# A change to a kernel

A Trainium2 kernel in raw Bass. Each change is traced through the code before it is run; then its result is given, and at the end why.

## The inputs

From the reference program:

~~~python
D_MODEL = 1024
BATCH = 1
SEQ = 1024
DEPTH = 2
DEC_BATCH = 8
DEC_SEQ = 8
PAST_LEN = 2048
PAGE_SIZE = 128
N_A = DEPTH // 2
N_B = DEPTH - N_A
D_RNN = D_MODEL
N_LRU_BLOCKS = 4
LRU_BW = D_RNN // N_LRU_BLOCKS
CONV_W = 4
C_GATE = 8.0
N_HEADS = 16
N_KV_HEADS = 4
HEAD_DIM = 64
GROUP = N_HEADS // N_KV_HEADS
WINDOW = 128
ATTN_BLOCK = WINDOW
N_BUCKETS = 32
MAX_DISTANCE = 128
D_FF = 3 * D_MODEL
FFN_CONV_W = 3
EPS = 1e-6
NEG_INF = -1e30
kernel_name = "yoco_rglru_swa_sink_convffn_step"
~~~

The reference program's inputs, by name, type and shape:

~~~text
x_prompt: float32 [1, 1024, 1024]
x_sample: float32 [8, 8, 1024]
state_lru_h: float32 [1, 8, 1024]
state_lru_conv: float32 [1, 8, 3, 1024]
state_ffn_conv: float32 [2, 8, 2, 3072]
cache_k_win: float32 [8, 128, 4, 64]
cache_v_win: float32 [8, 128, 4, 64]
a_norm: float32 [1, 1024]
a_w_in: float32 [1, 1024, 2048]
a_conv_w: float32 [1, 4, 1024]
a_conv_b: float32 [1, 1024]
a_gate_r_w: float32 [1, 4, 256, 256]
a_gate_r_b: float32 [1, 1024]
a_gate_i_w: float32 [1, 4, 256, 256]
a_gate_i_b: float32 [1, 1024]
a_lambda: float32 [1, 1024]
a_w_out: float32 [1, 1024, 1024]
kv_norm: float32 [1024]
w_kv: float32 [1024, 512]
b_kv: float32 [512]
k_norm: float32 [64]
b_norm: float32 [1, 1024]
w_q: float32 [1, 1024, 1024]
b_q: float32 [1, 1024]
q_norm: float32 [1, 64]
sinks: float32 [1, 16]
w_o: float32 [1, 1024, 1024]
b_o: float32 [1, 1024]
rel_bias: float32 [32, 16]
f_norm: float32 [2, 1024]
f_w_up: float32 [2, 1024, 6144]
f_conv_w: float32 [2, 3, 3072]
f_conv_b: float32 [2, 3072]
f_w_down: float32 [2, 3072, 1024]
~~~

## The kernel

This version passes the check below. Parts that the changes do not touch are left out, as marked.

~~~python
from contextlib import ExitStack
import numpy as np
import concourse.bass as bass
from concourse import mybir
P = 128
F32 = mybir.dt.float32
F32R = mybir.dt.float32r
ACT = mybir.ActivationFunctionType
ALU = mybir.AluOpType
AX_X = mybir.AxisListType.X
ds = bass.ds
D = 1024
SEQ = 1024
DEC_B = 8
DEC_T = 8
NS = DEC_B * DEC_T
T = SEQ + NS
KD = D // P
LRU_BLOCKS = 4
CONV_W = 4
# ... lines 21 to 25 left out
HD = 64
WIN = 128
# ... lines 28 to 38 left out
N_A = 0
N_OUT = N_A + 4 * LRU_BLOCKS
N_F0 = N_OUT + KD // 2
N_KV = N_F0 + NFB * (FB + KD // 2)
N_Q = N_KV + 2
N_O = N_Q + KD // 2
N_F1 = N_O + KD // 2
N_END = N_F1 + NFB * (FB + KD // 2)
(C_ANORM, C_CONVW, C_CONVB, C_RB, C_IB, C_LAM, C_KVN, C_BN, C_FN, C_BO, C_BQ, C_BKV, C_SCONV, C_SH) = \
# ... lines 48 to 51 left out
KB = WIN + 1
# ... lines 53 to 59 left out
        self.eng, self.sem, self.at = eng, sem, 0
    def mark(self, ins):
        ins.then_inc(self.sem, 1)
        self.at = self.at + 1
    def settle(self):
        self.eng.wait_ge(self.sem, self.at)
def wait(eng, sem, value):
    if not isinstance(value, int) or value > 0:
        eng.wait_ge(sem, value)
def build(nc, A):
    with ExitStack() as ctx:
        def sem(name):
            return ctx.enter_context(nc.semaphore(name))
        base = (nc.sbuf_base + 63) // 64 * 64
        top = [base]
        def at(name, shape, dt, offset):
            return nc.alloc_sbuf_tensor_at(name, shape, dt, offset=offset)
        def take(name, shape, dt):
            offset = top[0]
            top[0] += (int(np.prod(shape[1:])) * 4 + 31) // 32 * 32
            return at(name, shape, dt, offset)
# ... lines 81 to 83 left out
        reg_c = top[0]
        sc4 = take("sc4", [P, 4, T], F32R)
        reg_b = top[0]
        sb = take("sb", [P, 2 * FB, T], F32R)
        reg_end = top[0]
        raw = [take(f"raw{s}", [P, KD * P], F32) for s in range(2)]
        whi = [take(f"whi{s}", [P, KD * P], F32R) for s in range(2)]
        wlo = [take(f"wlo{s}", [P, KD * P], F32R) for s in range(2)]
        convin = take("convin", [P, 1120], F32)
        y = take("y", [P, T], F32)
        rstd = take("rstd", [P, T], F32)
# ... lines 95 to 98 left out
        fcol = take("fcol", [P, FT, NFROW], F32)
        fstash = take("fstash", [P, FT, 2 + 2 * DEC_B], F32)
        ident = take("ident", [P, P], F32)
        ones = take("ones", [P, P], F32)
        blockones = take("blockones", [P, P], F32)
        epst = take("epst", [P, 1], F32)
# ... lines 105 to 111 stand in the diff
        assert top[0] <= nc.sbuf_usable_end, top[0]
        def split_of(big):
            return ([big[:, k, :] for k in range(FB)] + [sc4[:, k, :] for k in range(2)],
                    [big[:, FB + k, :] for k in range(FB)] + [sc4[:, 2 + k, :] for k in range(2)])
        split_a, split_b = split_of(sa), split_of(sb)
# ... lines 117 to 122 stand in the diff
        qz = at("qz", [P, KD, T], F32, reg_a)
# ... lines 124 to 130 stand in the diff
        vp = at("vp", [P, NB - 1, 256], F32, top[0])
        ck = take("ck", [P, DEC_B, 256], F32)
        kct = take("kct", [P, 2, DEC_B * WIN], F32)
        cv = take("cv", [P, DEC_B, 256], F32)
        vnew = take("vnew", [DEC_T, DEC_B, 256], F32)
        pb = [take("pb0", [P, 4, 2 * WIN], F32), take("pb1", [P, 4, 2 * WIN], F32),
# ... lines 137 to 145 left out
        raw_ready = [sem(f"raw_ready{s}") for s in range(2)]
        hi_ready = [sem(f"hi_ready{s}") for s in range(2)]
        lo_ready = [sem(f"lo_ready{s}") for s in range(2)]
        bank_ready = [sem(f"bank_ready{b}") for b in range(6)]
        bank_free = [sem(f"bank_free{b}") for b in range(6)]
        rows_in = [sem(f"rows_in{i}") for i in range(9)]
# ... lines 152 to 170 left out
        kv_biased = sem("kv_biased")
        sp_exp = sem("sp_exp")
        sp_ready = sem("sp_ready")
        hist_ready = sem("hist_ready")
# ... lines 175 to 184 stand in the diff
        root_ready = sem("root_ready")
        scan_done = sem("scan_done")
        hlast_done = sem("hlast_done")
        z_ready = sem("z_ready")
        z_hi = sem("z_hi")
        z_lo = sem("z_lo")
        z_lo_pool = sem("z_lo_pool")
# ... lines 192 to 236 left out
        def chunk(c):
            return ds(CHUNKS[c][0], CHUNKS[c][1])
        def bank(b, c):
            return ps[:, b, 0:CHUNKS[c][1]]
        def sp_view(buf, hist):
            w = SEQ + hist
            return buf[:, 0:w], buf[:, w:w + DEC_B * (DEC_T + hist)].rearrange("p (b t) -> p b t", b=DEC_B)
        def gate_tiles(c, m):
# ... lines 245 to 252 stand in the diff
            return ap.rearrange("p (b t) -> p b t", b=DEC_B)
        def w_cols(w, col):
            return w.rearrange("(k p) n -> p k n", p=P)[:, :, ds(col, P)]
# ... lines 256 to 260 left out
        SET_BANK = [0, 1, 2, 3, 4, 5] + [0, 1, 2, 3, 4, 5] + [0, 1] + [2, 1, 4, 5, 2, 1] + [6, 7]
# ... lines 262 to 266 left out
        def lo_base(u):
            return 0 if u == 0 else 3 * KD + 3 * KD // 2 * (u - 1)
        def lo_base_pool(u):
# ... lines 270 to 275 stand in the diff
                return y[:, ds((i % 2) * 384, w)]
            return convin[:, ds(8 + (i % 2) * 384, w)]
        def root_buffer(i):
            return rstd if i >= 3 and i % 2 == 1 else convin
# ... lines 280 to 365 left out
        def _(eng):
            def token_rows(tt):
                if tt < 8:
                    src, dst = A["x_prompt"][0, tt * P:(tt + 1) * P, :], xrows[:, tt, :]
                else:
                    src, dst = A["x_sample"].rearrange("b t d -> (b t) d"), xrows[0:NS, 8, :]
                eng.dma_start(dst, src).then_inc(rows_in[tt], 16)
            def parameter_rows():
# ... lines 374 to 377 left out
                count = 0
# ... lines 379 to 382 left out
                for e in range(2):
                    for a in range(2):
                        dst = prow[14:15, a * 512:a * 512 + 512].rearrange("o (j e d) -> o j e d", j=4, e=2)[:, :, e, :]
                        eng.dma_start(dst, bq[:, a, e, :, :]).then_inc(prm_in, 16)
# ... lines 387 to 391 left out
                assert count == N_PRM, count
            def load(n, s, src, cols):
                if not isinstance(n, int):
                    n = eng.snap(eng.to_reg(n))
                    eng.wait_ge(rows_in[0], 16)
                wait(eng, lo_ready[s], n)
                eng.dma_start(raw[s][:, 0:cols].rearrange("p (k n) -> p k n", n=P), src).then_inc(raw_ready[s], 16)
# ... lines 399 to 415 stand in the diff
            conv_loads(0)
            for tt in range(6, 9):
                token_rows(tt)
            count = 0
            for layer in range(2):
                o = 20 * layer
                for r, src in ((0, A["f_conv_w"][layer]), (3, A["f_conv_b"][layer:layer + 1, :]),
# ... lines 423 to 434 left out
            with nc.allow_non_contiguous_dma(reason="a few single elements"):
                eng.dma_start(sinkb[:, :], bass.AP(A["sinks"].tensor, 0, [[0, P], [1, HEADS]])).then_inc(sink_in, 16)
# ... lines 437 to 532 left out
        def _(pe):
            pe.wait_ge(const_ready, 4)
            def set_up(first, end):
                for m in range(first, end):
# ... lines 537 to 552 left out
                    else:
                        _, tt, h = job
                        w = P if tt < 8 else NS
                        pe.wait_ge(rows_in[tt], 16)
                        for i in range(4):
                            k = 4 * h + i
# ... lines 559 to 572 stand in the diff
                last.then_inc(bank_ready[3 * s + c], 1)
            def unit(n, s, nk, m, before=None, stats_of=None):
                pe.wait_ge(hi_ready[s], n + 1)
                pe.wait_ge(lo_ready[s], n + 1)
                def stats_between(c, k):
                    if (c, k) == (1, nk - 2):
                        stats(stats_of, 0)
                for c in range(3):
                    piece(n, s, c, nk, m, before if stats_of is None else stats_between)
            def split_done(p, v=None):
                def before(c, k):
# ... lines 584 to 627 left out
            def normed(u):
                def before(c, k):
# ... lines 630 to 640 left out
            xc_split = ([xchi[:, k, :] for k in range(2)], [xclo[:, k, :] for k in range(2)])
            def lru_block(c, first=False):
                if first:
                    first_pair(0, split_a, 0, 0)
# ... lines 645 to 656 stand in the diff
            def z_split(base_count):
                def before(c, k):
# ... lines 659 to 676 stand in the diff
                            pe.matmul(out, whi[s][:, w], zlo, start=False, stop=False)
                            last = pe.matmul(out, wlo[s][:, w], zhi, start=False, stop=(k == KD - 1))
                        if ks[0] > 0:
                            last.then_inc(bank_ready[3 * s + c], 1)
            with pe.Fori(1, KD // 2 - 1) as i:
                for s in range(2):
                    unit(N_OUT + i, s, KD, split_a)
# ... lines 684 to 854 left out
            def values(p):
# ... lines 856 to 861 left out
                if b < NB:
                    for h in range(0 if b > 0 else 1, 2):
                        for e in range(2):
                            h0, col = HD * e, ds((2 * a + e) * HD, HD)
# ... lines 866 to 868 left out
                else:
                    pe.wait_ge(cache_gap, 2)
                    pe.wait_ge(vnew_in, 16 * DEC_B)
                    for r in range(DEC_B):
                        c0 = 32 * r
                        for new in range(2):
                            for e in range(2):
                                h0, col, pt = HD * e, ds((2 * a + e) * HD, HD), pt_buffer(2 * p + e)
# ... lines 877 to 884 left out
            for p in range(NPAIR):
                transposes(2 * p)
                if p >= 1:
                    values(p - 1)
                if p + 2 < NPAIR:
                    scores(p + 2)
# ... lines 891 to 897 stand in the diff
                    unit(N_O + i, s, KD, split_b)
            for s in range(2):
                unit(N_F1 - 1, s, KD, split_b, stats_of=3 if s == 1 else None)
            ffn(1, N_F1, split_a, sb, 2, 3)
# ... lines 902 to 904 left out
            for b in range(6):
                pe.wait_ge(bank_free[b], N_END)
# ... lines 907 to 916 left out
        def _(act):
            def set_up(first, end):
                for m in range(first, end, 2):
                    act.wait_ge(tr_ready, m + 1)
                    view, dst = job_out(setup[m], SET_BANK[m])
                    act.activation(dst, view, ACT.Copy).then_inc(tr_act, 1)
            def prep(n, s, cols, phase=""):
# ... lines 924 to 929 stand in the diff
            def square(v, k, c):
                act.wait_ge(sq_added, sq_base(v) + 3 * k + c - 2)
                act.activation(t1[:, chunk(c)], x[:, k, chunk(c)], ACT.Square).then_inc(sq_done, 1)
            def root(v, c):
                act.wait_ge(stat_ready, 3 * v + c + 1)
                act.activation(rstd[:, chunk(c)], bank(6 + c % 2, c), ACT.Sqrt, bias=epst[:, 0:1])\
                   .then_inc(stat_sqrt, 1)
            def norm_hi(u, v, chunks, m, between=None):
                for c in chunks:
                    for k in range(KD):
                        act.wait_ge(xn_mult, 24 * u + 8 * c + k + 1)
                        act.activation(m[0][k][:, chunk(c)], norm_buffer(u, 8 * c + k), ACT.Copy).then_inc(xn_hi, 1)
# ... lines 942 to 975 left out
            act.activation(spt[:, 1, :], spt[:, 0, :], ACT.Exp, scale=-1.0).then_inc(sp_exp, 1)
            def evac_conv(s, n, hist, convs, stashes):
                gp, gs = sp_view(convin, hist)
                wait(act, conv_done, convs)
                wait(act, stash_done, stashes)
                for c in range(3):
                    act.wait_ge(bank_ready[3 * s + c], n + 1)
                    lo, w = CHUNKS[c]
                    b = 3 * s + c
                    if c == 2:
                        act.activation(gs[:, :, hist:], requests(ps[:, b, SEQ - lo:w]), ACT.Copy)
                        w = SEQ - lo
                    act.activation(gp[:, hist + lo:hist + lo + w], ps[:, b, 0:w], ACT.Copy).then_inc(bank_free[b], 1)
            def lru_block(c, last):
# ... lines 990 to 1002 stand in the diff
                        apart()
# ... lines 1004 to 1037 stand in the diff
            lru_block(LRU_BLOCKS - 1, True)
            for k in range(KD - 2, KD):
                act.wait_ge(z_ready, k + 1)
                act.activation(split_a[0][k], z[:, k, :], ACT.Copy).then_inc(z_hi, 1)
            def squared(n, i, v, s, c):
                act.wait_ge(bank_free[3 * s + c], n + 1)
# ... lines 1044 to 1047 left out
            def residual(n, i, v, gain, big, last_cols, phase):
                for s in range(2):
                    for c in range(3):
                        squared(n, i, v, s, c)
                    kt = 2 * i + s
# ... lines 1053 to 1055 left out
            def last_residual(n, v, gain, m, last_cols, phase):
                i = KD // 2 - 1
                def highs(c):
                    for k in range(KD - 2, KD):
                        act.activation(m[0][k][:, chunk(c)], x[:, k, chunk(c)], ACT.Copy, scale=pcol[:, k, gain:gain + 1])\
                           .then_inc(xs_hi, 1)
# ... lines 1062 to 1245 left out
            for m in range(len(ends)):
                if m % 2 == 0:
                    act.wait_ge(tr_ready, NSET + m + 1)
                    view, dst = end_out(m)
                    act.activation(dst, view, ACT.Copy).then_inc(tr_act, 1)
            act.wait_ge(states_out, 16 * 8)
        @block.vector
        def _(dve):
# ... lines 1254 to 1260 left out
            def set_up(first, end):
                for m in range(first + 1, end, 2):
                    dve.wait_ge(tr_ready, m + 1)
                    view, dst = job_out(setup[m], SET_BANK[m])
                    dve.tensor_copy(dst, view).then_inc(tr_dve, 1)
            def prep(n, s, cols):
# ... lines 1267 to 1272 stand in the diff
            def norm(u, gain, v, chunks, m, between=None):
                if len(chunks) > 1:
                    for c in chunks:
# ... lines 1276 to 1303 left out
            def squares_in(c):
# ... lines 1305 to 1309 left out
                for k in range(SQ_ACT[c], KD):
                    seq.mark(dve.tensor_tensor(part if k > SQ_ACT[c] else total, x[:, k, chunk(c)], x[:, k, chunk(c)], ALU.mult))
                    seq.settle()
                    if k > SQ_ACT[c]:
                        ins = dve.tensor_tensor(total, total, part, ALU.add)
# ... lines 1315 to 1371 left out
            def conv(taps, hist, w, b, hists, free_banks, n, before):
                gp, gs = sp_view(convin, hist)
                before()
                for bk in free_banks:
                    dve.wait_ge(bank_free[bk], n + 1)
                dve.wait_ge(hist_ready, hists)
                yp, ys = y[:, 0:SEQ], requests(y[:, SEQ:T])
                for i in range(taps):
                    t = taps - 1 - i
                    for o, g, m in ((yp, gp[:, t:t + SEQ], "p"), (ys, gs[:, :, t:t + DEC_T], "s")):
                        if i == 0:
                            ins = dve.tensor_scalar(o, g, w(t), b, ALU.mult, ALU.add)
                        else:
                            ins = dve.scalar_tensor_tensor(o, g, w(t), o, ALU.mult, ALU.add)
                        if i < taps - 1:
                            seq.mark(ins)
                        else:
                            ins.then_inc(conv_done, 1)
                    if i < taps - 1:
                        seq.settle()
            def lru_block(c, last, start):
                seq.at = start
                for s in range(2):
# ... lines 1395 to 1440 stand in the diff
            lru_block(LRU_BLOCKS - 1, True, start + (LRU_BLOCKS - 1) * per)
# ... lines 1442 to 1449 stand in the diff
                dve.wait_ge(bank_ready[b], n + 1)
                xt = x[:, ds(2 * i + s, 1), chunk(c)].rearrange("p o t -> p (o t)")
                if bias_col is None:
                    ins = dve.tensor_tensor(xt, bank(b, c), xt, ALU.add)
                else:
                    ins = dve.scalar_tensor_tensor(xt, bank(b, c), pcol[:, ds(2 * i + s, 1), bias_col], xt,
                                                   ALU.add, ALU.add)
                ins.then_inc(bank_free[b], 1)
            def residual(n, i, next_cols, bias_col=None, last=False, low=None):
                for s in range(2):
# ... lines 1460 to 1463 left out
                    if low:
                        p, gain, big = low
                        kt = 2 * i + s
                        dve.wait_ge(bank_free[3 * s + 2], n + 1)
                        dve.wait_ge(xs_hi, xs_tiles(p) + kt + 1)
# ... lines 1469 to 1471 left out
            def last_residual(n, v, p, gain, m, next_cols, bias_col=None):
                i = KD // 2 - 1
                def lows(c):
                    for k in range(KD - 2, KD):
                        dve.wait_ge(xs_hi, xs_tiles(p) + FB + 2 * c + k - (KD - 2) + 1)
                        dve.wait_ge(bank_free[3 + c], n + 1)
                        dve.scalar_tensor_tensor(m[1][k][:, chunk(c)], x[:, k, chunk(c)], pcol[:, k, gain:gain + 1],
                                                 m[0][k][:, chunk(c)].bitcast(F32), ALU.mult, ALU.subtract)\
                           .then_inc(xs_lo, 1)
# ... lines 1481 to 1672 left out
            def take_out(p):
# ... lines 1674 to 1676 left out
                if b < NB:
                    dst = qz[:, 4 * a:4 * a + 4, b * WIN:(b + 1) * WIN]
                    dve.tensor_copy(dst, src.rearrange("p (j q) -> p j q", j=4)).then_inc(o_copied, 1)
                else:
                    dst = qz[:, 4 * a:4 * a + 4, SEQ:T].rearrange("p j (r t) -> p j r t", r=DEC_B)
                    dve.tensor_copy(dst, src[:, 0:32 * DEC_B].rearrange("p (r j t) -> p j r t", r=DEC_B, j=4))\
                       .then_inc(o_copied, 1)
            def request_queries(a):
                src = qz[:, 4 * a:4 * a + 4, SEQ:T].rearrange("p j (r t) -> p r j t", r=DEC_B)
                dst = convin[:, 256 * a:256 * a + 256].rearrange("p (r j t) -> p r j t", r=DEC_B, j=4)
# ... lines 1687 to 1694 left out
            def last_query_tile(i):
                t = 2 + KD - 1
                if i == 1:
                    seq.settle()
                    dve.scalar_tensor_tensor(qz[:, KD - 1, :], qz[:, KD - 1, :], qkn[:, 0:1], root_buffer(t)[:, 0:T],
                                             ALU.mult, ALU.mult).then_inc(hnorm, 1)
# ... lines 1701 to 1703 left out
            for n in range(NSTEP + 3):
# ... lines 1705 to 1709 left out
                    after_exp(n - 1)
                if n < 5:
                    last_query_tile(n)
                if 3 <= n < NSTEP + 3:
# ... lines 1714 to 1720 stand in the diff
            last_residual(N_F1 - 1, 3, 2, C_FN + 1, split_a, KD * P, bias_col=C_BO)
            ffn(1, N_F1)
            for m in range(len(ends)):
                if m % 2 == 1:
                    dve.wait_ge(tr_ready, NSET + m + 1)
                    view, dst = end_out(m)
                    dve.tensor_copy(dst, view).then_inc(tr_dve, 1)
        @block.gpsimd
        def _(pool):
# ... lines 1730 to 1734 left out
            def add(v, k, c):
                pool.wait_ge(sq_done, sq_base(v) + 3 * k + c + 1)
                pool.wait_ge(sq_added, sq_base(v) + 3 * k + c - 2)
                pool.tensor_tensor(t2[:, chunk(c)], t2[:, chunk(c)], t1[:, chunk(c)], ALU.add).then_inc(sq_added, 1)
# ... lines 1739 to 1758 left out
            for i, (c, k) in enumerate((c, k) for c in range(3) for k in range(SQ_ACT[c])):
# ... lines 1760 to 1763 left out
                else:
                    pool.wait_ge(sq_added, i)
                    pool.tensor_tensor(t2[:, chunk(c)], t2[:, chunk(c)], t, ALU.add).then_inc(sq_added, 1)
            pool.wait_ge(tr_act, n_set_act)
            pool.wait_ge(tr_dve, n_set_dve)
            def history(hist, src, convs, stashes):
                _, gs = sp_view(convin, hist)
                wait(pool, conv_done, convs)
                wait(pool, stash_done, stashes)
                pool.tensor_copy(gs[:, :, 0:hist], src.rearrange("p o (b w) -> p (o b) w", b=DEC_B))\
                    .then_inc(hist_ready, 1)
            def new_state(hist, dst_p, dst_s, b, n):
                gp, gs = sp_view(convin, hist)
                pool.wait_ge(bank_free[b], n + 1)
                pool.tensor_copy(dst_p, gp[:, SEQ:SEQ + hist].rearrange("p (o w) -> p o w", o=1))
                pool.tensor_copy(dst_s.rearrange("p o (b w) -> p (o b) w", b=DEC_B), gs[:, :, DEC_T:])\
                    .then_inc(stash_done, 1)
            def lru_block(c, last):
                for s in range(2):
                    kt = 2 * c + s
                    history(3, pcol[:, ds(kt, 1), C_SCONV:C_SCONV + 24], 2 * kt, kt)
# ... lines 1785 to 1799 stand in the diff
                    pool.tensor_copy(lstash[:, ds(kt, 1), 24:32].rearrange("p o b -> p (o b)"),
                                     requests(h[:, SEQ:T])[:, :, DEC_T - 1]).then_inc(hlast_done, 1)
            lru_block(0, False)
# ... lines 1803 to 1805 left out
            def ffn(layer):
                base = layer * FT
                with pool.Fori(0, FT) as f:
# ... lines 1809 to 1812 left out
                    pool.wait_ge(conv_done, 2 * (KD + g) + 2)
                    pool.tensor_copy(fstash[:, ds(f, 1), 0:2], gp[:, SEQ:SEQ + 2].rearrange("p (o w) -> p o w", o=1))
                    pool.tensor_copy(fstash[:, ds(f, 1), 2:18].rearrange("p o (b w) -> p (o b) w", b=DEC_B),
                                     gs[:, :, DEC_T:]).then_inc(stash_done, 1)
            pool.wait_ge(z_ready, KD)
            pool.wait_ge(hlast_done, KD)
# ... lines 1819 to 1827 left out
            for i in range(NSTEP):
# ... lines 1829 to 1831 left out
                if b < NB:
                    w = pb[i % NPB][:, :, (0 if b > 0 else WIN):]
                else:
# ... lines 1835 to 1841 stand in the diff
            pool.wait_ge(fst_cp, STATE0[1])
            ffn(1)
def onehot_strip():
# ... lines 1845 to 1860 left out
def kernel(**inputs):
# ... lines 1862 to 1866 left out
    arrays, A = {}, {}
    for name, a in [*inputs.items(), ("onehot", onehot_strip())]:
        a = _np.ascontiguousarray(a)
        arrays[f"in_{name}"] = a
        A[name] = nc.dram_tensor(f"in_{name}", a.shape, _mybir.dt.from_np(a.dtype), kind="ExternalInput").ap()
    for name, shape in _OUTS:
        A[name] = nc.dram_tensor(f"out_{name}", shape, _mybir.dt.float32, kind="ExternalOutput").ap()
# ... lines 1874 to 1876 left out
~~~

## The check

Each version is built for the chip and then run in the instruction-level simulator with its race detector on. The run must end, and the outputs must be finite and agree with the reference within bounds. A version can fail by a data race, a semaphore race, a deadlock, NaN or inf, wrong values, a read of memory that it has not written, or a refusal by the build. The simulator fills memory that was never written with NaN and refuses most reads of bytes that still belong to an earlier tile.

## Change 1, to the kernel above

~~~diff
--- before.py
+++ after.py
@@ -105,7 +105,7 @@
         qkn = take("qkn", [P, 2], F32)
         sp = take("sp", [P, 2, KD], F32)
         spt = take("spt", [P, 4, KD], F32)
-        h0a = take("h0a", [P, DEC_B], F32)
+        h0a = take("h0a", [P, 2, DEC_B], F32)
         sinkb = take("sinkb", [P, HEADS], F32)
         sinks_s = take("sinks_s", [P, KV_HEADS], F32)
         stat = take("stat", [P, 3, 4 * NPB], F32)
@@ -117,6 +117,7 @@
         z = at("z", [P, KD, T], F32, reg_b)
         xchi = at("xchi", [P, 2, T], F32R, reg_b + KD * T * 4)
         xclo = at("xclo", [P, 2, T], F32R, reg_b + (KD + 2) * T * 4)
+        xcf = at("xcf", [P, 4, T], F32, reg_b + KD * T * 4)
         xrows = at("xrows", [P, 9, D], F32, reg_b)
         prow = xrows[NS:NS + NPROW, 8, :]
         frow = at("frow", [NFROW, D_FF], F32, reg_b + 9 * D * 4)
@@ -124,7 +125,6 @@
         kf = at("kf", [P, 2, KT], F32, reg_a + KD * T * 4)
         reg_v = reg_a + KD * T * 4 + 2 * KT * 4
         vt = at("vt", [P, NB, 256], F32, reg_v)
-        tlast = at("tlast", [P, 2, T], F32, reg_c + 2 * T * 4)
         top[0] = reg_c
         bias = take("bias", [P, HEADS, 2 * WIN], F32)
         sbias = take("sbias", [P, KV_HEADS, LS], F32)
@@ -175,10 +175,12 @@
         conv_done = sem("conv_done")
         stash_done = sem("stash_done")
         gelu_done = sem("gelu_done")
+        branch_done = sem("branch_done")
         hhi_done = sem("hhi_done")
         hlo_done = sem("hlo_done")
         xc_hi = sem("xc_hi")
         xc_lo = sem("xc_lo")
+        xc_again = sem("xc_again")
         tanh_done = sem("tanh_done")
         a_ready = sem("a_ready")
         one_a2 = sem("one_a2")
@@ -245,8 +247,12 @@
             if m == 0:
                 return t1[:, :], t2[:, :]
             if isinstance(c, int) and c == LRU_BLOCKS - 1:
-                return tlast[:, 0, :], tlast[:, 1, :]
+                return convin[:, 8:8 + T], rstd[:, :]
             return tuple(z[:, ds(2 * c + 2 + i, 1), :].rearrange("p o t -> p (o t)") for i in range(2))
+        def block_input(m):
+            return (xcf[:, 0, :], y[:, :])[m]
+        def root_scratch(m):
+            return xcf[:, 2 + m, :]
         def blocks(ap):
             return ap.rearrange("p (b c) -> p b c", c=KB)
         def requests(ap):
@@ -270,6 +276,14 @@
             return 3 * KD // 2 * (u - 1)
         def xs_tiles(p):
             return 12 * p
+        Z_DVE = 3
+        Z_LO_PARTS = 2 * Z_DVE
+        Z_HI = 3 * (KD - 2) + 2
+        Z_LO = Z_LO_PARTS + 2
+        def z_split_by(c, k):
+            if c < 2 and k < Z_DVE:
+                return z_lo, Z_DVE * c + k + 1
+            return z_lo_pool, (KD - 2 - Z_DVE) * c + k + 1 - (Z_DVE if c < 2 else 0)
         def norm_buffer(u, i):
             w = CHUNKS[i // KD][1]
             if u == 0 or i % 4 < 2:
@@ -399,17 +413,24 @@
             w_in, w_out = A["a_w_in"][0], A["a_w_out"][0]
             def gate_w(w, c, m):
                 return w[0][ds(c, 1), :, m * P:(m + 1) * P].rearrange("a (k p) n -> p (a k) n", p=P)
+            def gate_load(n, s, w, c):
+                if not isinstance(n, int):
+                    n = eng.snap(eng.to_reg(n))
+                    eng.wait_ge(rows_in[0], 16)
+                wait(eng, lo_ready[s], n)
+                for m in range(2):
+                    dst = raw[s][:, 2 * P * m:2 * P * (m + 1)].rearrange("p (k n) -> p k n", n=P)
+                    eng.dma_start(dst, gate_w(w, c, m)).then_inc(raw_ready[s], 16)
             def conv_loads(c):
                 for s in range(2):
                     load(4 * c, s, w_cols(w_in, D + c * 256 + s * P), KD * P)
             def lru_loads(c):
                 if not isinstance(c, int):
                     conv_loads(c)
-                for s in range(2):
-                    load(4 * c + 1, s, w_cols(w_in, c * 256 + s * P), KD * P)
-                for m in range(2):
-                    load(4 * c + 2 + m, 0, gate_w(A["a_gate_r_w"], c, m), 2 * P)
-                    load(4 * c + 2 + m, 1, gate_w(A["a_gate_i_w"], c, m), 2 * P)
+                load(4 * c + 1, 0, w_cols(w_in, c * 256), KD * P)
+                gate_load(4 * c + 1, 1, A["a_gate_r_w"], c)
+                gate_load(4 * c + 2, 0, A["a_gate_i_w"], c)
+                load(4 * c + 3, 1, w_cols(w_in, c * 256 + P), KD * P)
             for tt in range(6):
                 token_rows(tt)
             parameter_rows()
@@ -559,14 +580,14 @@
                             last = pe.transpose(ps[:, bk, i * w:(i + 1) * w], xrows[0:w, tt, k * P:(k + 1) * P],
                                                 ident[0:w, 0:w])
                     last.then_inc(tr_ready, 1)
-            def piece(n, s, c, nk, m, before=None):
+            def piece(n, s, c, nk, m, before=None, k0=0):
                 wait(pe, bank_free[3 * s + c], n)
                 out = bank(3 * s + c, c)
                 mhi, mlo = m
                 for k in range(nk):
                     if before:
                         before(c, k)
-                    w = ds(k * P, P)
+                    w = ds((k0 + k) * P, P)
                     pe.matmul(out, whi[s][:, w], mhi[k][:, chunk(c)], start=(k == 0), stop=False)
                     pe.matmul(out, whi[s][:, w], mlo[k][:, chunk(c)], start=False, stop=False)
                     last = pe.matmul(out, wlo[s][:, w], mhi[k][:, chunk(c)], start=False, stop=(k == nk - 1))
@@ -645,12 +666,16 @@
                 else:
                     for s in range(2):
                         unit(4 * c, s, KD, split_a)
-                for s in range(2):
-                    unit(4 * c + 1, s, KD, split_a)
+                unit(4 * c + 1, 0, KD, split_a)
                 pe.wait_ge(xc_lo, 2 * c + 2)
-                for m in range(2):
-                    for s in range(2):
-                        unit(4 * c + 2 + m, s, 2, xc_split)
+                for s in (1, 0):
+                    n = 4 * c + 2 - s
+                    pe.wait_ge(hi_ready[s], n + 2)
+                    pe.wait_ge(lo_ready[s], n + 2)
+                    for m in range(2):
+                        for ch in range(3):
+                            piece(n + m, s, ch, 2, xc_split, k0=2 * m)
+                unit(4 * c + 3, 1, KD, split_a)
             lru_block(0, first=True)
             with pe.Fori(1, LRU_BLOCKS) as c:
                 lru_block(c)
@@ -659,18 +684,19 @@
                     pe.wait_ge(z_lo, base_count + k + 1)
                 return before
             for ks in (range(KD - 2), range(KD - 2, KD)):
-                for s in range(2):
-                    if ks[0] == 0:
-                        pe.wait_ge(hi_ready[s], N_OUT + 1)
-                        pe.wait_ge(lo_ready[s], N_OUT + 1)
-                    for c in range(3):
+                for c in range(3):
+                    for s in range(2):
                         if ks[0] == 0:
+                            if c == 0:
+                                pe.wait_ge(hi_ready[s], N_OUT + 1)
+                                pe.wait_ge(lo_ready[s], N_OUT + 1)
                             pe.wait_ge(bank_free[3 * s + c], N_OUT)
                         for k in ks:
                             if k < KD - 2:
-                                pe.wait_ge(z_lo_pool, k + 1)
+                                done, count = z_split_by(c, k)
+                                pe.wait_ge(done, count)
                             else:
-                                pe.wait_ge(z_lo, k - (KD - 2) + 1)
+                                pe.wait_ge(z_lo, Z_LO_PARTS + k - (KD - 2) + 1)
                             w, out = ds(k * P, P), bank(3 * s + c, c)
                             zhi, zlo = split_a[0][k][:, chunk(c)], split_a[1][k][:, chunk(c)]
                             pe.matmul(out, whi[s][:, w], zhi, start=(k == 0), stop=False)
@@ -891,7 +917,7 @@
                 transposes(2 * p + 1)
             values(NPAIR - 1)
             pe.wait_ge(o_copied, NPAIR)
-            unit(N_O, 0, KD, split_b, z_split(2))
+            unit(N_O, 0, KD, split_b, z_split(Z_LO))
             unit(N_O, 1, KD, split_b)
             with pe.Fori(1, KD // 2 - 1) as i:
                 for s in range(2):
@@ -924,6 +950,10 @@
                 act.wait_ge(raw_ready[s], raw_count_at(n, phase))
                 wait(act, bank_ready[3 * s + 2], n)
                 act.activation(whi[s][:, 0:cols], raw[s][:, 0:cols], ACT.Copy).then_inc(hi_ready[s], 1)
+            def prep_gates(n, s):
+                act.wait_ge(raw_ready[s], 16 * (n + 2))
+                act.wait_ge(bank_ready[3 * s + 2], n)
+                act.activation(whi[s][:, 0:4 * P], raw[s][:, 0:4 * P], ACT.Copy).then_inc(hi_ready[s], 2)
             act.wait_ge(const_ready, 4)
             def apart():
                 act.wait_ge(const_ready, 4)
@@ -990,13 +1020,13 @@
                 for s in range(2):
                     n, kt = 4 * c, 2 * c + s
                     evac_conv(s, n, 3, 2 * kt, kt)
-                    prep(n + 1, s, KD * P)
+                    if s == 0:
+                        prep(n + 1, 0, KD * P)
+                    else:
+                        prep_gates(n + 1, 1)
                     act.wait_ge(conv_done, 2 * kt + 2)
                     act.activation(xchi[:, s, :], y[:, :], ACT.Copy).then_inc(xc_hi, 1)
-                wait(act, hlast_done, 2 * c)
-                wait(act, z_ready, 2 * c)
-                for s in range(2):
-                    n = 4 * c + 1
+                def branch(s, n, prepare):
                     for ch in range(3):
                         b = 3 * s + ch
                         act.wait_ge(bank_ready[b], n + 1)
@@ -1004,34 +1034,66 @@
                         act.activation(z[:, ds(2 * c + s, 1), chunk(ch)], bank(b, ch).rearrange("p (o t) -> p o t", o=1),
                                        ACT.Gelu_apprx_tanh).then_inc(bank_free[b], 1)
                         if ch == 1:
-                            prep(n + 1, s, 2 * P)
+                            prepare()
+                wait(act, hlast_done, 2 * c)
+                wait(act, z_ready, 2 * c)
+                branch(0, 4 * c + 1, lambda: prep_gates(4 * c + 2, 0))
                 if last:
-                    act.wait_ge(bank_ready[5], 4 * c + 2)
-                    for k in range(KD - 2):
-                        act.wait_ge(z_ready, k + 1)
-                        act.activation(split_a[0][k], z[:, k, :], ACT.Copy).then_inc(z_hi, 1)
-                for m in range(2):
-                    n, kt = 4 * c + 2 + m, 2 * c + m
-                    for s, t, col in zip(range(2), gate_tiles(c, m), (C_RB, C_IB)):
+                    act.wait_ge(stash_done, KD)
+                    act.wait_ge(conv_done, 2 * KD)
+                for s, col in ((1, C_RB), (0, C_IB)):
+                    for m in range(2):
+                        n, kt = 4 * c + 2 - s + m, 2 * c + m
+                        t = gate_tiles(c, m)[1 - s]
                         for ch in range(3):
                             b = 3 * s + ch
                             apart()
                             act.wait_ge(bank_ready[b], n + 1)
                             act.activation(t[:, chunk(ch)], bank(b, ch), ACT.Sigmoid,
                                            bias=pcol[:, ds(kt, 1), col]).then_inc(bank_free[b], 1)
-                            if ch == 1:
-                                prep(n + 1, s, 2 * P if m == 0 else KD * P)
+                            if m == 1 and ch == 1:
+                                prep(n + 1, s, KD * P)
+                act.wait_ge(bank_free[5], 4 * c + 3)
+                act.wait_ge(bank_free[2], 4 * c + 4)
+                apart()
+                act.wait_ge(xc_again, c + 1)
                 for m in range(2):
-                    n, kt = 4 * c + 2 + m, 2 * c + m
-                    t = gate_tiles(c, m)[0]
-                    act.wait_ge(bank_free[2], n + 1)
-                    apart()
-                    act.activation(rstd[:, :], t, ACT.Tanh, scale=sp[:, 0, ds(kt, 1)]).then_inc(tanh_done, 1)
+                    kt = 2 * c + m
+                    act.activation(root_scratch(m), gate_tiles(c, m)[0], ACT.Tanh, scale=sp[:, 0, ds(kt, 1)])\
+                       .then_inc(tanh_done, 1)
+                for m in range(2):
+                    kt, t = 2 * c + m, gate_tiles(c, m)[0]
                     apart()
                     act.wait_ge(tanh_done, kt + 1)
                     act.activation(t, t, ACT.Exp, scale=sp[:, 1, ds(kt, 1)]).then_inc(a_ready, 1)
-                    act.wait_ge(one_a2, kt + 1)
-                    act.activation(y[:, :], y[:, :], ACT.Sqrt).then_inc(root_ready, 1)
+                def roots(m):
+                    act.wait_ge(one_a2, 2 * c + m + 1)
+                    act.activation(block_input(m), block_input(m), ACT.Sqrt).then_inc(root_ready, 1)
+                if not last:
+                    roots(0)
+                    roots(1)
+                    branch(1, 4 * c + 3, lambda: prep(4 * c + 4, 1, KD * P))
+                    return
+                def highs(ch, ks):
+                    for k in ks:
+                        act.wait_ge(z_ready, k + 1)
+                        act.activation(split_a[0][k][:, chunk(ch)], z[:, k, chunk(ch)], ACT.Copy).then_inc(z_hi, 1)
+                def taken(ch):
+                    act.wait_ge(bank_ready[3 + ch], 4 * c + 4)
+                    act.activation(z[:, KD - 1, chunk(ch)], bank(3 + ch, ch), ACT.Copy).then_inc(bank_free[3 + ch], 1)
+                taken(0)
+                highs(0, range(KD - 2))
+                prep(4 * c + 4, 1, KD * P)
+                roots(0)
+                taken(1)
+                highs(1, range(Z_DVE))
+                roots(1)
+                highs(1, range(Z_DVE, KD - 2))
+                taken(2)
+                highs(2, range(KD - 2))
+                for ch in range(3):
+                    act.wait_ge(bank_free[3 + ch], 4 * c + 4)
+                act.activation(z[:, KD - 1, :], z[:, KD - 1, :], ACT.Gelu_apprx_tanh).then_inc(branch_done, 1)
             lru_block(0, False)
             with act.Fori(1, LRU_BLOCKS - 1) as c:
                 lru_block(c, False)
@@ -1267,6 +1329,10 @@
                 dve.wait_ge(hi_ready[s], n + 1)
                 dve.tensor_tensor(wlo[s][:, 0:cols], raw[s][:, 0:cols], whi[s][:, 0:cols].bitcast(F32), ALU.subtract)\
                    .then_inc(lo_ready[s], 1)
+            def prep_gates(n, s):
+                dve.wait_ge(hi_ready[s], n + 2)
+                dve.tensor_tensor(wlo[s][:, 0:4 * P], raw[s][:, 0:4 * P], whi[s][:, 0:4 * P].bitcast(F32), ALU.subtract)\
+                   .then_inc(lo_ready[s], 2)
             def recip(v, c):
                 dve.wait_ge(stat_sqrt, 3 * v + c + 1)
                 seq.mark(dve.reciprocal(rstd[:, chunk(c)], rstd[:, chunk(c)]))
@@ -1395,46 +1461,75 @@
                     n, kt = 4 * c, 2 * c + s
                     wait(dve, xc_lo, kt)
                     conv(CONV_W, 3, lambda t: pcol[:, ds(kt, 1), C_CONVW + t], pcol[:, ds(kt, 1), C_CONVB], kt + 1,
-                         (3 * s, 3 * s + 1, 3 * s + 2), n, lambda: prep(n + 1, s, KD * P))
+                         (3 * s, 3 * s + 1, 3 * s + 2), n,
+                         lambda: prep(n + 1, 0, KD * P) if s == 0 else prep_gates(n + 1, 1))
                     dve.wait_ge(xc_hi, kt + 1)
                     dve.tensor_tensor(xclo[:, s, :], y[:, :], xchi[:, s, :].bitcast(F32), ALU.subtract)\
                        .then_inc(xc_lo, 1)
-                for s in range(2):
-                    prep(4 * c + 2, s, 2 * P)
-                for m in range(2):
-                    for s in range(2):
-                        prep(4 * c + 3 + m, s, 2 * P if m == 0 else KD * P)
-                for m in range(2):
-                    n, kt = 4 * c + 2 + m, 2 * c + m
-                    ta, tb = gate_tiles(c, m)
-                    dve.wait_ge(xc_lo, 2 * c + 2)
-                    seq.mark(dve.tensor_tensor(y[:, :], xchi[:, m, :].bitcast(F32), xclo[:, m, :].bitcast(F32), ALU.add))
+                prep_gates(4 * c + 2, 0)
+                prep(4 * c + 3, 1, KD * P)
+                def gated(m):
+                    dve.wait_ge(bank_free[2], 4 * c + 3 + m)
+                    tb = gate_tiles(c, m)[1]
+                    seq.mark(dve.tensor_tensor(tb, tb, block_input(m), ALU.mult))
+                def decay(m):
+                    kt, ta, yb = 2 * c + m, gate_tiles(c, m)[0], block_input(m)
+                    dve.wait_ge(a_ready, kt + 1)
+                    seq.mark(dve.tensor_tensor(yb, ta, ta, ALU.mult))
                     seq.settle()
-                    dve.wait_ge(bank_free[5], n + 1)
-                    seq.mark(dve.tensor_tensor(tb, tb, y[:, :], ALU.mult))
-                    seq.settle()
-                    dve.wait_ge(a_ready, kt + 1)
-                    seq.mark(dve.tensor_tensor(y[:, :], ta, ta, ALU.mult))
-                    seq.settle()
-                    dve.scalar_tensor_tensor(y[:, :], y[:, :], 1.0, rstd[:, :], ALU.add, ALU.mult).then_inc(one_a2, 1)
-                    first1, first2 = (requests(t[:, SEQ:T])[:, :, 0] for t in (ta, tb))
+                    dve.scalar_tensor_tensor(yb, yb, 1.0, root_scratch(m), ALU.add, ALU.mult).then_inc(one_a2, 1)
+                    first1 = requests(ta[:, SEQ:T])[:, :, 0]
                     h0 = pcol[:, ds(kt, 1), C_SH:C_SH + DEC_B].rearrange("p o b -> p (o b)")
-                    seq.mark(dve.tensor_tensor(h0a[:, :], first1, h0, ALU.mult))
+                    seq.mark(dve.tensor_tensor(h0a[:, m, :], first1, h0, ALU.mult))
                     seq.settle()
                     seq.mark(dve.tensor_scalar(first1, first1, 0.0, None, ALU.mult))
+                def scan(m):
+                    kt, (ta, tb) = 2 * c + m, gate_tiles(c, m)
+                    first2 = requests(tb[:, SEQ:T])[:, :, 0]
                     dve.wait_ge(root_ready, kt + 1)
-                    seq.mark(dve.tensor_tensor(tb, tb, y[:, :], ALU.mult))
+                    seq.mark(dve.tensor_tensor(tb, tb, block_input(m), ALU.mult))
                     seq.settle()
-                    seq.mark(dve.tensor_tensor(first2, first2, h0a[:, :], ALU.add))
+                    seq.mark(dve.tensor_tensor(first2, first2, h0a[:, m, :], ALU.add))
                     seq.settle()
                     dve.tensor_tensor_scan(tb, ta, tb, 0.0, ALU.mult, ALU.add).then_inc(scan_done, 1)
-                    if last:
-                        dve.wait_ge(scan_done, kt + 1)
-                        dve.wait_ge(z_ready, kt)
-                        zt = z[:, ds(kt, 1), :].rearrange("p o t -> p (o t)")
-                        dve.tensor_tensor(zt, zt, tb, ALU.mult).then_inc(z_ready, 1)
+                def lows(ch):
+                    for k in range(Z_DVE):
+                        dve.wait_ge(z_hi, (KD - 2) * ch + k + 1)
+                        dve.tensor_tensor(split_a[1][k][:, chunk(ch)], z[:, k, chunk(ch)],
+                                          split_a[0][k][:, chunk(ch)].bitcast(F32), ALU.subtract).then_inc(z_lo, 1)
+                dve.wait_ge(xc_lo, 2 * c + 2)
+                dve.wait_ge(bank_ready[2], 4 * c + 4)
+                dve.tensor_tensor(xcf[:, 0, :], xcf[:, 0, :], xcf[:, 2, :], ALU.add).then_inc(xc_again, 1)
+                prep(4 * c + 4, 0, KD * P)
+                dve.wait_ge(xc_again, c + 1)
+                for m in range(2):
+                    gated(m)
+                seq.settle()
+                decay(0)
+                if last:
+                    lows(0)
+                decay(1)
+                if last:
+                    prep(4 * c + 4, 1, KD * P)
+                scan(0)
+                if last:
+                    lows(1)
+                scan(1)
+                if not last:
+                    prep(4 * c + 4, 1, KD * P)
+                    return
+                for m in range(2):
+                    kt = 2 * c + m
+                    dve.wait_ge(scan_done, kt + 1)
+                    dve.wait_ge(z_ready, kt)
+                    if m == 0:
+                        dve.wait_ge(bank_free[2], 4 * c + 2)
+                    else:
+                        dve.wait_ge(branch_done, 1)
+                    zt = z[:, ds(kt, 1), :].rearrange("p o t -> p (o t)")
+                    dve.tensor_tensor(zt, zt, gate_tiles(c, m)[1], ALU.mult).then_inc(z_ready, 1)
             start = seq.at
-            per = 2 * 2 * (CONV_W - 1) + 2 * 7
+            per = 2 * 2 * (CONV_W - 1) + 2 * 6
             lru_block(0, False, start)
             with dve.Fori(1, LRU_BLOCKS - 1) as c:
                 lru_block(c, False, start + c * per)
@@ -1442,8 +1537,7 @@
             assert seq.at == start + LRU_BLOCKS * per, (seq.at, start, per)
             for k in range(KD - 2, KD):
                 dve.wait_ge(z_ready, k + 1)
-                dve.wait_ge(z_hi, k + 1)
-                dve.wait_ge(hlast_done, KD)
+                dve.wait_ge(z_hi, 3 * (KD - 2) + k - (KD - 2) + 1)
                 dve.tensor_tensor(split_a[1][k], z[:, k, :], split_a[0][k].bitcast(F32), ALU.subtract).then_inc(z_lo, 1)
             def added(n, i, s, c, bias_col):
                 b = 3 * s + c
@@ -1714,7 +1808,7 @@
                     copies(n - 3)
             take_out(NPAIR - 1)
             for k in range(KD):
-                dve.wait_ge(z_hi, KD + k + 1)
+                dve.wait_ge(z_hi, Z_HI + k + 1)
                 dve.tensor_tensor(split_b[1][k], qz[:, k, :], split_b[0][k].bitcast(F32), ALU.subtract).then_inc(z_lo, 1)
             with dve.Fori(0, KD // 2 - 1) as i:
                 residual(N_O + i, i, KD * P, bias_col=C_BO, low=(2, C_FN + 1, sa))
@@ -1785,15 +1879,19 @@
                     pool.wait_ge(hist_ready, kt + 1)
                     new_state(3, lstash[:, ds(kt, 1), 32:35], lstash[:, ds(kt, 1), 0:24], 3 * s + 2, 4 * c)
                 if last:
-                    for k in range(KD - 2):
-                        pool.wait_ge(z_hi, k + 1)
-                        pool.tensor_tensor(split_a[1][k], z[:, k, :], split_a[0][k].bitcast(F32), ALU.subtract)\
-                            .then_inc(z_lo_pool, 1)
+                    for ch in range(3):
+                        for k in range(Z_DVE if ch < 2 else 0, KD - 2):
+                            pool.wait_ge(z_hi, (KD - 2) * ch + k + 1)
+                            pool.tensor_tensor(split_a[1][k][:, chunk(ch)], z[:, k, chunk(ch)],
+                                               split_a[0][k][:, chunk(ch)].bitcast(F32), ALU.subtract).then_inc(z_lo_pool, 1)
                 for m in range(2):
                     kt = 2 * c + m
                     h = gate_tiles(c, m)[1]
                     pool.wait_ge(scan_done, kt + 1)
                     if not last:
+                        if m == 1:
+                            for b in range(3, 6):
+                                pool.wait_ge(bank_free[b], 4 * c + 4)
                         zt = z[:, ds(kt, 1), :].rearrange("p o t -> p (o t)")
                         pool.tensor_tensor(zt, zt, h, ALU.mult).then_inc(z_ready, 1)
                     pool.tensor_copy(lstash[:, ds(kt, 1), 35:36], h[:, SEQ - 1:SEQ].rearrange("p (o t) -> p o t", o=1))
@@ -1835,7 +1933,7 @@
                     w = pb[i % NPB][:, :, :].rearrange("p a b -> p (a b)")[:, 0:2 * LS].rearrange("p (h s) -> p h s", h=2)
                 pool.wait_ge(inv_ready, i + 1)
                 pool.tensor_tensor(w, w, inv.broadcast_to([P, m, w.shape[2]]), ALU.mult).then_inc(p_ready, 1)
-            pool.wait_ge(z_hi, KD + 1)
+            pool.wait_ge(z_hi, Z_HI + 1)
             pool.wait_ge(o_copied, NPAIR)
             sum_squares(3)
             pool.memset(convin[:, 0:FFN_W - 1], 0.0)
~~~

### Trace

1. Hunks in order:
- `h0a` becomes `[P, 2, DEC_B]`, adding 32 bytes.
- `xcf` (4 tiles) overlays `xchi`/`xclo`.
- `tlast` is dropped. New semaphores are `branch_done` and `xc_again`.
- The last block's m=1 gate tiles become `convin[8:8+T]` and `rstd`. The new helpers are `block_input`, `root_scratch` and `z_split_by`.
- Loads put both gate matrices of one kind in one slot (r in slot 1, i in slot 0), and the second branch weight moves to n=4c+3.
- PE gets `k0`, a new gate order, and the output projection loops chunk before s.
- ACT gets `prep_gates`, `branch`, split tanh/exp/roots, and `taken`/`highs` in the last block.
- DVE gets `gated`/`decay`/`scan`/`lows`, with `per` ending in 2*6. A `hlast_done` wait goes.
- Pool makes low parts by chunk and waits on `bank_free[3..5]`. The z_hi/z_lo bases change.

2. Weight slots, c=0. Slot 0 receives conv, branch and two gate DMAs, so raw_ready[0] is 16, 32, 64. Slot 1 receives conv, two gate DMAs and branch: 16, 48, 64. `prep_gates` waits `16 * (n + 2)`: n=1 gives 48, n=2 gives 64, both full totals. The next load into slot 1 waits lo_ready[1] >= 3, reached by `then_inc(lo_ready[s], 2)` on top of 1, so no later DMA can fill either count early. PE waits `hi_ready[s], n + 2`: 3 for s=1 and 4 for s=0, which match. An increment of 2 is the one new form; the Trainium skill's overview gives compute increments as 1 while DMA takes 16, and nothing printed shows a refusal of 2. This stays a small risk.

3. PE gate indices: `piece(n + m, s, ch, 2, xc_split, k0=2 * m)` reads weight columns 256m to 256m+255, where `gate_load` put block m. Bank counts for c: bank_ready[5] goes 4c+1 (conv), +2, +3 (gates), +4 (branch 1). bank_ready[2] goes 4c+1, +2 (branch 0), +3, +4. ACT evacuates `n = 4c+2-s+m` and waits n+1: 4c+2 and 4c+3 for s=1, 4c+3 and 4c+4 for s=0. `gate_tiles[1 - s]` with C_RB on s=1 keeps r in ta. Consistent for c=0, 1 and 3.

4. Can overwriting whi outrun PE? `prep(n + 1, s)` at m==1, ch==1 gives n+1=4c+3 for s=1, waiting bank_ready[5] >= 4c+3, after both gate groups. For s=0 it waits bank_ready[2] >= 4c+4. Both come after PE's last read of the slot.

5. Does xcf collide with PE reads? DVE adds `xcf[:, 0, :]` and `xcf[:, 2, :]` after `bank_ready[2], 4 * c + 4`. MATMULs complete in program order, and s=1 gates precede s=0 gates, so every read of xchi and xclo is over. Its bytes were written as xchi[0] and xclo[0] at the same offsets, with DVE holding `xc_hi` and `xc_lo` waits. Tanh writes tiles 2 and 3 only after `xc_again, c + 1`, so DVE's read of tile 2 is past. Tile 1 is unused.

6. DVE chain: both `gated` results are settled before `decay(0)` overwrites xcf[0] and `decay(1)` overwrites y. Decay reads the scratch after a_ready, which ACT raises behind `tanh_done, kt + 1`. The zeroing of `first1` follows a settle covering ta*ta and the h0a product. In `scan(0)` the settle after `tb*yb` also covers that zeroing. Marks: 12 in the convs, 2 gated, 6 decay, 4 scan, total 24, equal to 12 + 2*6.

7. Next block reuse: y is rewritten by conv after `scan(1)`'s product settled. ACT rewrites xchi[0] after conv_done, later than the DVE scan. xclo[0] is rewritten after decay's read, ordered by root_ready. z[2c] and z[2c+1] were gate tiles of c-1, and ACT waits hlast_done and z_ready at 2c before both branches. Pool multiplies z[2c+1] only after `bank_free[b], 4 * c + 4` on banks 3 to 5.

8. Last block, convin and rstd as gate tiles: ACT first waits `stash_done, KD` (8) and `conv_done, 2 * KD` (16), closing every conv reader. 8+1088=1096 fits in 1120. The removed DVE wait on hlast_done protected the old `tlast` bytes, which were sc4 tiles 2 and 3 (the low tiles k=6, 7). No gate lives there now. Does rstd get overwritten while Pool copies h? Pool waits `hlast_done, KD` before its later work, and the next root needs statistics after it; part of that chain is in lines left out.

9. Do `highs` overwrite split_a under unit(15,1)? `taken(0)` waits bank_ready[3] >= 16, so the chunk 0 reads are complete; pieces for chunks 1 and 2 read other columns. `highs(1)` follows `taken(1)` and `highs(2)` follows `taken(2)`. z[7] was a c=2 gate tile, released by hlast_done >= 6. Gelu then runs in place after all three bank_free waits, and DVE's m=1 product waits `branch_done, 1`.

10. Counts: z_hi gets 6+6+6+2=20=Z_HI. DVE and Pool wait 6*ch+k+1, and ACT emits k in order even around `roots(1)`. z_lo gets 3+3+2=8=Z_LO. Pool's low parts are 3, 3 and 6; `z_split_by` gives 1..3, 4..6 and 7..12. PE's final pair waits 7 and 8. The tail waits z_hi >= 19 and 20.

11. Deadlock in the last block: DVE runs decay(0), lows(0) (z_hi 3), decay(1), prep(16,1), scan(0), lows(1) (z_hi 9), scan(1). ACT runs taken(0), highs(0), prep(16,1), roots(0), taken(1), three highs, roots(1). highs(0) needs z_ready 6 from Pool's c=2 work. prep(16,1) needs load 16, which needs lo_ready[1] >= 16, given by the earlier `prep(4 * c + 3, 1, KD * P)`. roots(0) needs decay(0), before lows(0). No cycle. For c<3, DVE's closing prep waits hi from ACT's `branch(1)`, after roots(1), whose decay(1) is already issued. It advances.

12. Output projection: in the first pass six banks hold one open group each, with `start=(k == 0)` once per bank, so no group clears another's bits. bank_free is 16 on each of the six before its own start, as required by N_OUT.

13. Forecast: no fault was found in the printed lines. The riskiest access is the early chunk-wise overwrite of split_a while unit(15,1) still runs, closed by `act.wait_ge(bank_ready[3 + ch], 4 * c + 4)`. Remaining doubt lies in the increment of 2 and in the unseen later users of rstd and convin. The version should pass.

Verdict before the run: it passes the check (chance of passing: 83 in 100).

### Result

The version read memory that it had not written, or went out of bounds.

~~~text
RuntimeError: Attempt to read data for sbuf tensor xcf_81 (id: 38) accessed memory that's potentially conflicting with
  - xchi_79 (line 76, 
~~~

## Trying a fix

The message says that a read named through `xcf` touched bytes which the simulator still holds for `xchi`; the text is cut inside the `xchi_79` entry. Step 5 orders the engines at these bytes but treats equal offsets as sufficient. ACT writes `xchi[:, s, :]` and DVE writes `xclo[:, s, :]`. The new sum then reads them as `xcf[:, 0, :]` and `xcf[:, 2, :]`, before anything was written through `xcf`. That added line is the fault; the old sum read `xchi` and `xclo` with `bitcast(F32)`. A repair must read through the writing tensors. Tile 1 of `xcf` is free after the gate matmuls, because the input for m=1 is in `y`; writing there also avoids reading and replacing the same bytes under two names. Tiles 2 and 3 are written by Tanh before DVE reads them, so they need no change.

~~~diff
--- before.py
+++ after.py
@@ -251,5 +251,5 @@
             return tuple(z[:, ds(2 * c + 2 + i, 1), :].rearrange("p o t -> p (o t)") for i in range(2))
         def block_input(m):
-            return (xcf[:, 0, :], y[:, :])[m]
+            return (xcf[:, 1, :], y[:, :])[m]
         def root_scratch(m):
             return xcf[:, 2 + m, :]
@@ -1500,5 +1500,6 @@
                 dve.wait_ge(xc_lo, 2 * c + 2)
                 dve.wait_ge(bank_ready[2], 4 * c + 4)
-                dve.tensor_tensor(xcf[:, 0, :], xcf[:, 0, :], xcf[:, 2, :], ALU.add).then_inc(xc_again, 1)
+                dve.tensor_tensor(xcf[:, 1, :], xchi[:, 0, :].bitcast(F32), xclo[:, 0, :].bitcast(F32), ALU.add)\
+                   .then_inc(xc_again, 1)
                 prep(4 * c + 4, 0, KD * P)
                 dve.wait_ge(xc_again, c + 1)
~~~

The sum now reads each operand through its writer, and every later read of `xcf` follows a write through `xcf`. Tile 1 is overwritten only after `bank_ready[2]` reaches `4 * c + 4`, past all matmuls on `xchi[:, 1, :]`; the next block rewrites it after `conv_done`. No count or space total changes. The main risk is a second fault in the later part of the block or in the last block, which this read may have hidden. Chance of passing: 80 in 100.

The patched version passed the check.

The run confirms that reading through `xchi` and `xclo` removes the refusal; the patched version was not run on a chip. By the code the sum reads the same bytes in the same order as before, so the patch only quiets the check. The need for the move to tile 1 is not proven. The move gives up no overlap.

## Why change 1 failed

The deciding rule comes from the stated check: most reads of bytes that still belong to another tensor are refused, even where the address is right. Before the change, the sum used the names under which ACT and DVE had written its inputs.

By the code only the checker objects: the bytes are the intended ones, and `xc_hi` and `xc_lo` order the add after their writers. A chip run of the failing version: not run.

The trace in hindsight. Step 5 went wrong. It wrote "Its bytes were written as xchi[0] and xclo[0] at the same offsets" and closed on the semaphore waits, without testing the name under which the bytes were written. The two `at(...)` lines beside the new `xcf` line, and the absence of any earlier write through `xcf`, showed the fault before the run.

Step 13 therefore ranked the wrong access as riskiest: the chunk-wise overwrite of `split_a` passed unchanged in the patched version. Its doubt about the increment of 2 is also gone for the build and simulator, since that version keeps it. The counts hold on recount: 24 marks per block, `Z_HI` 20 and `Z_LO` 8.

To carry over. When a change adds a tensor laid over existing ones with `at`, check for each read of the shared bytes, through the new name or an old one, that the last write to those bytes went through the same name. An older write under that name is not enough if another tensor has been written there since, as `xchi` is in every block. Matching addresses and sound semaphore order do not satisfy this checker's ownership rule.
